# A change to a kernel

A Trainium2 kernel in raw Bass. Each change is traced through the code before it is run; then its result is given, and at the end why.

## The inputs

From the reference program:

~~~python
D_MODEL = 2048
BATCH = 1
SEQ = 256
DEPTH = 1
GRID_W = 64
CTX_LEN = 256
EPS = 1e-6
RWKV_HEADS = 16
RWKV_HEAD = 64
RWKV_DIM = RWKV_HEADS * RWKV_HEAD
DECAY_LORA = 96
AAA_LORA = 96
GATE_LORA = 256
N_DIR = 2
DECAY_SCALE = math.exp(-0.5)
LNX_EPS = 64e-5
MLA_HEADS = 16
Q_LORA = 512
KV_LORA = 512
QK_NOPE = 128
QK_ROPE = 64
V_HEAD = 128
ROPE_THETA = 10000.0
ATTN_SCALE = (QK_NOPE + QK_ROPE) ** -0.5
Q_BLOCK = 128
D_FF = 5632
CONV_W = 3
N_BRANCH = 2
RWKV_IN = 3 * RWKV_DIM + N_DIR * DECAY_LORA + N_DIR * AAA_LORA + GATE_LORA
MLA_IN = Q_LORA + KV_LORA + QK_ROPE
GATE_IN = N_BRANCH * D_MODEL
D_IN = RWKV_IN + MLA_IN + GATE_IN
RWKV_SPLITS = [RWKV_DIM, 2 * RWKV_DIM, 3 * RWKV_DIM,
               3 * RWKV_DIM + N_DIR * DECAY_LORA,
               3 * RWKV_DIM + N_DIR * (DECAY_LORA + AAA_LORA)]
DEPTH_2 = 2
D_POOL = D_MODEL // 2
D_ATTN = D_MODEL // 2
D_MIX = D_POOL + D_ATTN
POOL_WINDOWS = (2, 4, 8, 16)
N_POOL_GROUPS = len(POOL_WINDOWS)
O_POOL_V = 0
def setup_inputs(seed=0):
    out = dict(first_inputs(seed))
    for name, value in second_inputs(seed + 1).items():
        if name != "x":
            out[name + "_2"] = value
    return out
def setup_inputs(seed=0):
    import zlib
    import numpy as np
    out = dict(_drawn_inputs(seed))
    spreads = {}
    factors = {'norm_mix_pre': 4.66,
     'norm_mix_post': 8.0,
     'norm_ffn_pre': 6.715,
     'norm_ffn_post': 8.0,
     'rwkv_k_k': 46.211,
     'rwkv_k_a': 6.018,
     'rwkv_lnx_w': 38.494,
     'rwkv_lnx_b': 37.079,
     'mla_q_norm': 8.0,
     'mla_kv_norm': 8.0,
     'gate_b': 8.0,
     'ffn_conv_b': 8.0,
     'norm_w_2': 4.159,
     'pool_scale_2': 6.495,
     'q_norm_w_2': 8.0,
     'k_norm_w_2': 8.0,
     'lambda_q1_2': 3.711,
     'lambda_k1_2': 23.709,
     'lambda_k2_2': 7.969,
     'subln_w_2': 42.324}
    for name, (base, spread) in spreads.items():
        noise = np.random.default_rng([zlib.crc32(name.encode()), seed]).standard_normal(out[name].shape)
        drawn = base * np.exp(spread * noise) if base else spread * noise
        out[name] = __import__('jax').numpy.asarray(drawn.astype(out[name].dtype))
    for name, factor in factors.items():
        out[name] = (out[name] * factor).astype(out[name].dtype)
    return out
~~~

## The kernel

This version passes the check below. Parts that the changes do not touch are left out, as marked.

~~~python
from contextlib import ExitStack
import numpy as np
import concourse.bass as bass
from concourse import mybir
F32 = mybir.dt.float32
F32R = mybir.dt.float32r
ACT = mybir.ActivationFunctionType
ALU = mybir.AluOpType
AX = mybir.AxisListType
P = 128
D = 2048
DC = D // P
TOK = 256
T2 = 2 * TOK
N = 512
EPS = 1e-6
RW = 1024
LORA = 96
# ... lines 19 to 27 left out
POOL_WINDOWS = (2, 4, 8, 16)
# ... lines 29 to 36 stand in the diff
          ("rwkv", 8, 0, 0, 0), ("gate", 8, 16, 4, 3), ("rproj", 4, 8, 4, 3), ("mproj", 4, 16, 4, 3),
# ... lines 38 to 41 left out
def _bases():
# ... lines 43 to 46 left out
        c, b, d = c + n * nc_, b + n * nb, d + n * nd
# ... lines 48 to 58 stand in the diff
       ("subln", 2), ("lambda", 8)]
# ... lines 60 to 122 left out
def head_constants():
    c = np.zeros((P, HCOLS), np.float32)
    half, row = np.arange(P) // 64, np.arange(P) % 32
# ... lines 126 to 131 left out
def at(labels, label, it=0, base=0):
# ... lines 133 to 135 left out
        self.eng, self.sem, self.n = eng, sem, 0
# ... lines 137 to 140 left out
def build(nc, A, out):
    ctx = ExitStack()
    with ctx:
        def sem(name):
            return ctx.enter_context(nc.semaphore(name))
        SBUF0 = 16512
        def sb(name, shape, kb, dt=F32):
            return nc.alloc_sbuf_tensor_at(name, shape, dt, offset=SBUF0 + int(kb * 1024))
        psum = ctx.enter_context(nc.psum_tensor("psum", [P, 8, 512], F32))
        PS = [psum[:, i, :] for i in range(8)]
# ... lines 151 to 157 stand in the diff
        sc = sb("sc", [P, DC, 32], 43)
        con = sb("con", [P, CCOLS], 45)
        vec = sb("vec", [P, VCOLS], 64.75)
        mod1 = sb("mod1", [P, 96, 2], 67)
        mod2 = sb("mod2", [P, 96, 2], 67.75)
# ... lines 163 to 169 left out
        D0 = 70
# ... lines 171 to 202 left out
        cond_e = sb("cond_e", [P, 2, D], D0 + 74)
        junk_e = sb("junk_e", [P, 2, HALF], D0 + 125)
        cond_l = sb("cond_l", [P, 2, D], D0 + 121.75)
        junk_l = sb("junk_l", [P, 2, HALF], D0 + 113.75)
# ... lines 207 to 231 left out
        kk = sb("kk", [P, T2], D0 + 102)
# ... lines 233 to 249 left out
        pv2 = sb("pv2", [P, 2], D0 + 124.375)
# ... lines 251 to 285 left out
        mixhi0 = sb("mixhi0", [P, 2, T2], D0 + 96, F32R)
# ... lines 287 to 292 stand in the diff
        rs2 = sb("rs2", [P, T2], D0 + 130)
# ... lines 294 to 320 left out
        blk_free = sem("blk_free")
        ada_in = [sem(f"ada_in{i}") for i in range(ADA_RAW)]
        ada_hin = [sem(f"ada_hin{i}") for i in range(8)]
        ada_used = sem("ada_used")
        ada_out = sem("ada_out")
        ada_fin = sem("ada_fin")
        mod_ready = sem("mod_ready")
        sc_zero = sem("sc_zero")
        red_in = [sem(f"red_in{i}") for i in range(2)]
        red_done = sem("red_done")
        cond_in = sem("cond_in")
# ... lines 332 to 337 stand in the diff
        n_std = sem("n_std")
# ... lines 339 to 361 left out
        rw_in2 = sem("rw_in2")
# ... lines 363 to 412 left out
        at_dve = [sem(f"at_dve{l}") for l in range(2)]
# ... lines 414 to 424 left out
        AT_PE, AT_ACT, AT_DVE = [[], []], [[], []], [[], []]
# ... lines 426 to 458 left out
        cond_keep = nc.dram_tensor("cond_keep", (P, 2, D), F32, kind="Internal").ap()
# ... lines 460 to 462 left out
        def _(sp):
# ... lines 464 to 477 left out
            def ada_group(g):
                col = (g + 4) % ADA_HEAD * N
                for kh in range(8):
                    n = 8 * g + kh
                    if n >= 8:
                        sp.wait_ge(ada_used, n - 7)
                    sp.dma_start(ada_head[:, kh, :, :], A["w_ada"][256 * kh:256 * kh + 256, col:col + N].rearrange("(a p) n -> p a n", p=P)).then_inc(ada_hin[kh], 16)
# ... lines 485 to 489 left out
            sp.dma_start(con[:, CFIRST:CCOLS], A["consts"][:, CFIRST:CCOLS]).then_inc(const_in, 16)
# ... lines 491 to 518 left out
            with sp.Fori(0, 10) as it:
                c = C0["ffn"] + it * 48
                col, r0, r1 = sp.snap(it * N + N), sp.snap(it * N), sp.snap(it * N + 256)
# ... lines 522 to 525 left out
            for l in range(2):
# ... lines 527 to 539 left out
                with sp.Fori(0, 4) as it:
                    col = sp.snap(it * N)
                    seg(cols(A["w_out_2"][l], col), C0[f"out{l}"] + it * 16, 0, 16)
# ... lines 543 to 547 left out
# ... lines 548 to 562 stand in the diff
            pool.wait_ge(mla_dve, 8 * len(MLA_DVE))
            pool.dma_start(o_keep, oT[:, :, :]).then_inc(o_saved, 16)
            pool.dma_start(cond_e[:, :, :], A["cond"]).then_inc(cond_in, 16)
            pool.sem_inc(sh_free, 1)
# ... lines 567 to 573 stand in the diff
                        n_red = base + (2 * m + 1) * n // 16 + 4
                    pool.wait_ge(sh_done, p_ * 4 + m + 2)
                    if p_ < 4:
                        pool.dma_start(rkv[p_ * 4 + 8 + m, :, :], sh_out[:, m, :]).then_inc(sh_st[m], 16)
                    else:
                        pool.dma_start(rkv[p_ * 4 - 16 + m, :, TOK:T2], sh_out[:, m, 0:TOK]).then_inc(sh_st[m], 16)
                for m in range(4):
                    pool.wait_ge(sh_st[m], p_ * 16 + 16)
                pool.sem_inc(sh_free, 1)
                if p_ == 0:
                    pool.wait_ge(cond_ready, 2)
                    pool.dma_start(cond_keep, cond_e[:, :, :]).then_inc(cond_st, 16)
# ... lines 586 to 592 left out
            def keys_in(k0, r0):
                pool.dma_start(k_t[:, :], rkv[bass.ds(k0, 1), :, :].rearrange("o p t -> p (o t)")).then_inc(rw_in, 16)
                pool.dma_start(pv[:, 0:7], A["pvec"][bass.ds(r0, 1), :, :].rearrange("o p t -> p (o t)")).then_inc(rw_in, 16)
            def lora_in(f0):
                pool.dma_start(lw2[0:LORA, 0:2, :], A["w2"][:, :, bass.ds(f0, P)]).then_inc(rw_in, 16)
                pool.dma_start(lw2[0:LORA, 2:4, :], A["a2"][:, :, bass.ds(f0, P)]).then_inc(rw_in, 16)
            def receptance_in(r0):
                pool.dma_start(r_t[:, :], rkv[bass.ds(r0, 1), :, TOK:T2].rearrange("o p t -> p (o t)")).then_inc(rw_in, 16)
            def values_in(v0):
                pool.dma_start(v_t[:, :], rkv[bass.ds(v0, 1), :, :].rearrange("o p t -> p (o t)")).then_inc(v_in, 16)
            keys_in(8, 0)
            lora_in(0)
            receptance_in(0)
            values_in(16)
            pool.wait_ge(red_done, RED_EARLY)
            for c in range(ADA_RAW):
                ada_half("w_ada", ADA_HEAD * N, 0, 0, c)
# ... lines 610 to 638 stand in the diff
            with pool.Fori(0, 7) as it:
                pair(it, pool.snap, False)
            pair(7, int, True)
            pool.wait_ge(rw_dve, len(FIRST_DVE) + 8 * len(RW_DVE))
            pool.dma_start(pv2[:, :], A["pvec2"][8, :, :]).then_inc(rw_in2, 16)
            pool.wait_ge(rw_in, 9 * 5 * 16)
            pool.wait_ge(v_in, 8 * 16)
            pool.wait_ge(rw_in2, 8 * 2 * 16 + 16)
# ... lines 647 to 653 stand in the diff
            pool.dma_start(oT[:, :, :], o_keep).then_inc(o_in, 16)
            reduce_in(RED_EARLY + 4 + 2 * RED_GATE, RED_EARLY + 7 * RED_GATE + 4)
            pool.wait_ge(o_in, 16)
# ... lines 657 to 665 stand in the diff
            pool.wait_ge(crow_in, 16)
            for l in range(2):
# ... lines 668 to 673 left out
# ... lines 674 to 679 stand in the diff
# ... lines 680 to 686 left out
        def _(pe):
            def ada_mm(kh, src):
                for kk in range(2):
                    for nh in range(2):
                        t = 32 * (2 * kk + nh)
                        mm = pe.matmul(PS[4][t:t + 32, 0:256], sc[:, 2 * kh + kk, :], src[:, kk, nh * 256:nh * 256 + 256],
                                       start=(kh == 0), stop=(kh == 7), tile_position=(0, t))
                mm.then_inc(ada_used, 1)
            def ada_half(it, j, kh):
# ... lines 696 to 702 stand in the diff
                for m in range(2):
                    mm = pe.transpose(PS[4][:, 256 + m * P:256 + m * P + P], ada_sb[:, m * P:m * P + P], ident)
                mm.then_inc(ada_fin, 1)
# ... lines 706 to 741 left out
            def head_group(g):
                if g:
                    pe.wait_ge(mod_ready, g)
                for kh in range(8):
                    pe.wait_ge(ada_hin[kh], 16 * g + 16)
# ... lines 747 to 757 left out
            def shifts(k):
# ... lines 759 to 770 left out
            pe.wait_ge(mod_ready, ADA_HEAD)
# ... lines 772 to 855 left out
            def lora(m, k, slot):
# ... lines 857 to 902 left out
            for it in range(8):
# ... lines 904 to 910 left out
                def ada(j, *khs):
                    for kh in khs:
                        ada_half(it, j, kh)
# ... lines 914 to 1011 left out
# ... lines 1012 to 1086 stand in the diff
                    pe.wait_ge(lora_act, 4)
                for k in range(2):
# ... lines 1089 to 1109 stand in the diff
                        for h in range(2):
                            mm = pe.matmul(PS[(7, 5)[d]][HS[h], ch(i % 2)], g1t[d][HS[h], SCAN[d][i], :], state(d, i)[HS[h], :], start=True, stop=True)
                        done(mm, f"Z{d}{i}")
# ... lines 1113 to 1121 stand in the diff
                        c = SCAN[d][i] - 4
# ... lines 1123 to 1157 left out
            f1 = rows(lambda k: fhi[:, k, :], lambda k: flo[:, k, :], TOK)
            f1_up = rows(lambda k: fhi[:, k, :], lambda k: flo[:, k, :], TOK, 4)
            ud = [rows(lambda k: uhi[:, k, :], lambda k: ulo[:, k, :], TOK, b) for b in (4, 0)]
            def down(c0, lc0, g, gate_b=None):
                pe.wait_ge(u_lo, g * 4 + 4)
                free = [False, gate_b is not None and (lambda m: pe.wait_ge(blk_free, gate_b + m + 1)),
# ... lines 1164 to 1168 left out
            for it in range(10):
                c, b = C0["ffn"] + it * 48, B0["ffn"] + it * 8
                seg(c, 0, 16, b, 4, f1, False, between=lambda k: k == 3 and pe.wait_ge(blk_free, b))
# ... lines 1172 to 1188 left out
            for l in range(2):
# ... lines 1190 to 1195 left out
                T = T2 if l == 0 else TOK
# ... lines 1197 to 1221 left out
                def heads(it):
                    c, b0 = C0[f"qkv{'ab'[it]}{l}"], B0[f"qkv{'ab'[it]}{l}"]
                    def norms(k):
# ... lines 1225 to 1235 left out
                        if k in (6, 12):
                            half = k // 12
# ... lines 1238 to 1315 left out
        def _(act):
# ... lines 1317 to 1325 left out
            def ada_take(g):
                act.wait_ge(ada_used, g * 8 + 8)
                act.activation(ada_sb[:, :], PS[4][:, 0:256], ACT.Copy).then_inc(ada_out, 1)
# ... lines 1329 to 1552 left out
            for it in range(8):
# ... lines 1554 to 1593 left out
# ... lines 1594 to 1600 stand in the diff
# ... lines 1601 to 1614 left out
# ... lines 1615 to 1628 stand in the diff
# ... lines 1629 to 1631 left out
            for half, dst in enumerate((g_rwkv, g_mla)):
                for it in range(4):
                    c, d0 = C0["gate"] + half * 64 + it * 16, D1["gate"] + half * 12 + it * 3
                    if half == 0 and it == 0:
                        hi(c, (3, 4, 5, 6))
                        act.wait_ge(rw_pe, at(LAST_PE, "vr", 0, 8 * len(RW_PE) + len(FIRST_PE)))
                        act.activation(yacc[:, :], PS[7][:, 0:TOK], ACT.Sqrt, bias=C("eps", 1, 2)).then_inc(rw_act, 1)
# ... lines 1639 to 1646 left out
                    for m in range(4):
                        block_done(c + 16, d0, m, 4)
                        act.activation(dst[:, bass.ds(it * 4 + m, 1), :], PS[it % 2 * 4 + m][:, 0:TOK].unsqueeze(1), ACT.Sigmoid,
                                       bias=Vd("gate_b", it * 4 + 16 * half + m)).then_inc(blk_free, 1)
# ... lines 1651 to 1756 left out
            for l in range(2):
# ... lines 1758 to 1762 left out
                T = T2 if l == 0 else TOK
# ... lines 1764 to 1780 left out
                def heads(it):
# ... lines 1782 to 1789 left out
                    for i in range(3):
# ... lines 1791 to 1794 left out
# ... lines 1795 to 1800 stand in the diff
# ... lines 1801 to 1803 left out
# ... lines 1804 to 1809 stand in the diff
# ... lines 1810 to 1825 left out
                def attention(it, k):
                    for u in units_at(l, k, 0):
                        nk = TOK if units[u][1] < 2 else T2
                        act.wait_ge(at_dve[l], at(AT_DVE[l], f"mx{u}", it))
# ... lines 1830 to 1839 left out
                def gates(name, it):
                    for k in range(32):
# ... lines 1842 to 1846 left out
                        if it == 1 and k == 31:
                            act.wait_ge(at_dve[l], 2 * len(AT_DVE[l]))
# ... lines 1849 to 1884 left out
        def _(dve):
            own = Own(dve, dve_own)
            def lo(c0, lcs, width=N):
                for lc in lcs:
# ... lines 1889 to 1907 stand in the diff
            na, nf, nt = [0], [0], [0]
            def norm_scale(n, rs, part=1):
                dve.wait_ge(n_std, R0[n] + part)
                own.then(dve.reciprocal(rs, rs))
            def add_square(n, q, sq, acc):
# ... lines 1913 to 1915 left out
                dve.tensor_tensor(acc, sq[:, 0, :] if q == 1 else acc, sq[:, q % 2, :], ALU.add).then_inc(n_add, 1)
            def rest(T, buf, dst, upto_):
                while rest.n < upto_:
# ... lines 1919 to 1921 left out
                    dve.tensor_tensor(d[0], like(buf[:, d[2], 0:T], d[0]), d[1].bitcast(F32), ALU.subtract).then_inc(n_lo, 1)
                    rest.n += 1
            rest.n, rest.dst = 0, {}
            def modulated(T, src, buf, rs, hi_of, lo_of, after, width=N, first=None):
                for k in range(DC):
# ... lines 1927 to 1933 left out
                    dve.tensor_tensor(buf[:, i % 2, 0:T], src(k), rs[:, 0:T], ALU.mult).then_inc(n_tt, 1)
# ... lines 1935 to 1940 left out
            def gained(n, T, src, buf, rs, g, hi_of, lo_of):
                for k in range(n):
# ... lines 1943 to 1947 left out
                    dve.scalar_tensor_tensor(buf[:, 1 + i % 2, 0:T], src(k), g(k), rs[:, 0:T], ALU.mult, ALU.mult).then_inc(n_f32, 1)
                    rest.dst[i] = (lo_of(k), hi_of(k), 1 + i % 2)
                    na[0] += 1
                rest(T, buf, None, na[0])
            dve.memset(sc[:, :, :], 0.0).then_inc(sc_zero, 1)
            dve.wait_ge(const_in, 48)
# ... lines 1954 to 1960 stand in the diff
                if g == 1:
                    norm_scale(XT, nrs0[:, :])
            dve.wait_ge(mod_ready, 4)
            own.then(dve.scalar_tensor_tensor(gain[:, :, :], mod1[:, 16:32, :], 1.0, V("mix_pre", 0, 16).unsqueeze(2).to_broadcast([P, 16, 2]),
                                              ALU.add, ALU.mult))
# ... lines 1966 to 1972 stand in the diff
# ... lines 1973 to 2040 left out
            def shift(m, mu, n, dst, latents=False, src=None):
# ... lines 2042 to 2046 left out
                dve.scalar_tensor_tensor(dst, src[:, :, 1:TOK + 1], mu_keep[:, bass.ds(mu, 1)], sh_a[:, s, :], ALU.mult, ALU.add).then_inc(sh_done, 1)
# ... lines 2048 to 2053 left out
            def r_shift(it, m):
                if m == 0:
                    dve.wait_ge(sh_free, it + 5)
                shift(m, it * 4 + m, (B0["r"] + it * 4 + m + 1, it * 4 + 16 + m + 1), sh_out[:, m, 0:TOK].unsqueeze(1), True)
            def lora_shift(m):
                shift(m, 24 + m, (B0["lora"] + m + 1, 24 + m + 1), both((wl if m < 2 else al)[:, m % 2, :]))
            def lo_reduced(c, cond, junk, n, skip=0, width=N, after=N, shifts=None):
                for i in range(skip, 16):
                    lo(c, (LA + i,), after if LA + i >= 16 else width)
# ... lines 2063 to 2069 stand in the diff
                c = C0["kv"] + it * 16
# ... lines 2071 to 2088 left out
                if it:
# ... lines 2090 to 2096 stand in the diff
                if i % 2 == 0 and i < 8:
# ... lines 2098 to 2101 left out
            assert lo_reduced.n == RED_EARLY
# ... lines 2103 to 2198 left out
            for it in range(8):
# ... lines 2200 to 2233 left out
                def state(d, i):
                    c = SCAN[d][i]
# ... lines 2236 to 2245 stand in the diff
                mask_keys(0)
# ... lines 2247 to 2249 left out
                mask_keys(1)
# ... lines 2251 to 2257 stand in the diff
                level(0, 4)
# ... lines 2259 to 2262 left out
                key_unit(done, pe_at)
# ... lines 2264 to 2270 stand in the diff
                solved(1)
# ... lines 2272 to 2275 left out
                for i in range(1, 7):
# ... lines 2277 to 2279 left out
                        pe_at("al0")
# ... lines 2281 to 2287 stand in the diff
            dve.wait_ge(rw_in2, 8 * 32 + 16)
# ... lines 2289 to 2291 left out
            def split_lo(src, hi_, lo_, g, n=4):
                s = slice(n * g, n * g + n)
# ... lines 2294 to 2312 left out
            for it in range(4):
# ... lines 2314 to 2319 left out
                for m in range(4):
                    block_done(c + 8, D1["rproj"] + it * 3, m, 4)
                    n = bass.ds(it * 4 + m, 1)
                    TT(mrg[:, n, :], PS[it % 2 * 4 + m][:, 0:TOK].unsqueeze(1), g_rwkv[:, n, :], ALU.mult).then_inc(blk_free, 1)
            dve.wait_ge(blk_free, B0["mproj"])
            for it in range(4):
                c = C0["mproj"] + it * 16
# ... lines 2327 to 2333 stand in the diff
# ... lines 2334 to 2349 left out
            def residual(n, dst, src, g0, post, ready):
# ... lines 2351 to 2355 left out
                for k in range(DC):
                    if k % 4 == 0:
                        own.then(TT(src[:, k:k + 4, :], src[:, k:k + 4, :], rs[:, 0:TOK].unsqueeze(1).to_broadcast([P, 4, TOK]), ALU.mult))
# ... lines 2359 to 2365 stand in the diff
            modulated(TOK, lambda k: x1[:, k, :], nap3, nrs3, lambda k: fhi[:, k, :], lambda k: flo[:, k, :], C0["ffn0"])
# ... lines 2367 to 2401 left out
            def lo_ffn(c, lc0, n):
# ... lines 2403 to 2409 stand in the diff
                lo_ffn(c, 0, RED_FFN[it] // 2)
# ... lines 2411 to 2413 left out
                lo_ffn(c, 32, RED_FFN[it] - RED_FFN[it] // 2)
                gated(c + 48, d0 + 15, it + 1)
            for n in range(4):
# ... lines 2417 to 2421 left out
                lo(C0["ffn1"], range(4 * n + 2 + LA, 4 * n + 4 + LA))
# ... lines 2423 to 2430 stand in the diff
                    norm_scale(X2, nrs6[:, TOK:T2], 2)
# ... lines 2432 to 2442 left out
                T = T2 if l == 0 else TOK
# ... lines 2444 to 2477 left out
# ... lines 2478 to 2485 stand in the diff
                            dve.wait_ge(at_act[l], at(AT_ACT[l], f"sq{b}", it))
                            dve.wait_ge(at_pe[l], at(AT_PE[l], f"r{b // 2}", it))
# ... lines 2488 to 2512 stand in the diff
# ... lines 2513 to 2569 left out
# ... lines 2570 to 2575 stand in the diff
# ... lines 2576 to 2605 left out
def layout(x):
# ... lines 2607 to 2624 left out
    pvec2 = np.stack([fm(v).T for v in (x["rwkv_lnx_w"][0], x["rwkv_lnx_b"][0])], 2)
    pvec2 = np.concatenate([np.zeros_like(pvec2[:1]), pvec2], 0)
# ... lines 2627 to 2631 left out
    cond = np.tile(np.stack([x["c_2"].reshape(D), x["c_ctx_2"].reshape(D)])[None], (P, 1, 1))
    w_ada_2 = np.concatenate(list(x["w_ada_2"]), 1)
# ... lines 2634 to 2638 left out
    lora = lambda w: np.concatenate([w[0].transpose(1, 0, 2), np.zeros((LORA, 2, P), np.float32)], 2)
    return {"consts": constants(), "hconsts": head_constants(), "vec": vec, "pvec": pvec, "pvec2": pvec2, "cT": cT, "xT": feature_major(np.concatenate([x["ctx"][0], x["x"][0]], 0)), "ctx_2T": feature_major(x["ctx_2"][0]),
            "w_ada": x["w_ada"][0], "w_in": w_in, "w_kpe": np.ascontiguousarray(np.concatenate([kpe, kpe], 1)),
# ... lines 2642 to 2648 stand in the diff
    arrays = layout({k: np.asarray(v) for k, v in inputs.items()})
    nc = bacc.Bacc("TRN2", target_bir_lowering=False, num_devices=1)
    A = {k: nc.dram_tensor(f"in_{k}", a.shape, F32, kind="ExternalInput").ap() for k, a in arrays.items()}
    out = nc.dram_tensor("out", (P, DC, TOK), F32, kind="ExternalOutput").ap()
    build(nc, A, out)
    r = run_bass_kernel_spmd(nc, [{f"in_{k}": a for k, a in arrays.items()}], core_ids=[0])
    return np.ascontiguousarray(r.results[0]["out"].reshape(P, DC, TOK).transpose(2, 1, 0)).reshape(1, TOK, D)
~~~

## The check

Each version is built for the chip and then run in the instruction-level simulator with its race detector on. The run must end, and the outputs must be finite and agree with the reference within bounds. A version can fail by a data race, a semaphore race, a deadlock, NaN or inf, wrong values, a read of memory that it has not written, or a refusal by the build. The simulator fills memory that was never written with NaN and refuses most reads of bytes that still belong to an earlier tile. The race detector takes semaphore waits and drains, with what follows from them, as order. Queue order serves between TensorE's matmuls and transposes, except in the row-tile case below; on another engine it does not order a compute instruction's write after an earlier compute instruction's read, whatever the distance. It also counts as data races, when nothing orders them, two engines on one PSUM bank and 32-partition quadrant, reads included; two matmuls from different row tiles of one tiling mode into one bank and quadrant; and two Pool instructions in which different Q7 cores both read or both write the same 16 partitions, the cores being counted from each operand's start partition. A wait on an engine's compute instruction covers its earlier compute instructions. Most reads of SBUF or PSUM bytes last written under another tensor's name are refused, padding included.

## Change 1, to the kernel above

~~~diff
--- before.py
+++ after.py
@@ -29,8 +29,9 @@
 RAW = 4
 HL = 4
 LA = 3
-ADA_RAW = 3
+ADA_RAW = 2
 ADA_HEAD = 8
+ADA_PAIR = 2
 HALF = D // 2
 PHASES = [("ckv", 1, 16, 4, 3), ("kpe", 1, 16, 1, 0), ("cq", 1, 16, 4, 3), ("mla", 8, 8, 7, 7),
           ("kv", 4, 16, 4, 3), ("r", 2, 16, 4, 3), ("lora", 1, 16, 4, 3), ("gl", 1, 16, 2, 1),
@@ -48,11 +49,15 @@
     return chunk, block, done
 C0, B0, D1 = _bases()
 RED_FIRST = 8
-RED_KV0, RED_KV, RED_R, RED_GL, RED_GATE, RED_WOUT = 0, 16, 3, 0, 7, 8
-RED_EARLY = RED_KV0 + 3 * RED_KV + 2 * RED_R + RED_KV + RED_GL
-RED_MID = RED_EARLY + 7 * RED_GATE + 4 * RED_WOUT
-RED_ALL = 256
-RED_FFN = [11 if i < RED_ALL - RED_MID - 100 else 10 for i in range(10)]
+RED_KV, RED_R, RED_LORA, RED_GATE, RED_MPROJ, RED_WOUT = 20, 3, 16, 7, 4, 8
+RED_EARLY = 3 * RED_KV + 2 * RED_R + RED_LORA
+RED_PROJ = RED_EARLY + 7 * RED_GATE + 4 * RED_MPROJ
+RED_MID = RED_PROJ + 4 * RED_WOUT
+RED_ALL = 384
+RED_VALUES, RED_A, RED_B = 8, (8, 20, 10), (20, 20, 0)
+RED_TURN = RED_ALL - sum(RED_B)
+RED_LATE = RED_TURN - sum(RED_A) - RED_VALUES
+RED_FFN = [(RED_LATE - RED_MID) * (i + 1) // 10 - (RED_LATE - RED_MID) * i // 10 for i in range(10)]
 VEC = [("b_ada", 96), ("mix_pre", 16), ("mix_post", 16), ("ffn_pre", 16), ("ffn_post", 16), ("gate_b", 32),
        ("conv_w0", 44), ("conv_w1", 44), ("conv_w2", 44), ("conv_b", 44), ("q_norm", 4), ("kv_norm", 4),
        ("mu", 30), ("b_ada_2", 96), ("norm_2", 32), ("pool_scale", 16), ("qn_2", 2), ("kn_2", 2),
@@ -151,7 +156,7 @@
         raw = sb("raw", [P, RAW, 2, N], 0)
         whi = sb("whi", [P, HL, N], 16, F32R)
         wlo = sb("wlo", [P, HL, N], 24, F32R)
-        ada_raw = [sb(f"ada_raw{i}", [P, 2, N], kb) for i, kb in enumerate((32, 36, 60.5))]
+        ada_raw = [sb(f"ada_raw{i}", [P, 2, N], kb) for i, kb in enumerate((32, 36))]
         red_raw = [sb(f"red_raw{i}", [P, HALF], 32 + 4 * i) for i in range(2)]
         ada_head = sb("ada_head", [P, 8, 2, N], 70 + 64)
         ada_sb = sb("ada_sb", [P, 256], 40)
@@ -287,6 +292,11 @@
         mixlo0 = sb("mixlo0", [P, 2, T2], D0 + 100, F32R)
         v2 = sb("v2", [P, 4, N], D0 + 112)
         pr = sb("pr", [P, 3, 2, T2], D0 + 120)
+        red_a = [sb(f"red_a{i}", [P, HALF], D0 + 112 + 4 * i) for i in range(2)]
+        red_b = [sb(f"red_b{i}", [P, HALF], D0 + 120 + 4 * i) for i in range(2)]
+        cond_a = sb("cond_a", [P, 2, D], D0 + 80)
+        cond_b = sb("cond_b", [P, D], D0 + 112)
+        junk_1 = sb("junk_1", [P, HALF], 60.5)
         aTs = sb("aTs", [P, 2, 4, P], D0 + 132)
         sq2 = sb("sq2", [P, 4, T2], D0 + 120)
         rope2 = sb("rope2", [P, 2, TOK], D0 + 128)
@@ -332,6 +342,7 @@
         cond_ready = sem("cond_ready")
         cond_st = sem("cond_st")
         cond_in2 = sem("cond_in2")
+        cond_in3 = sem("cond_in3")
         sc_ready = sem("sc_ready")
         n_sq = sem("n_sq")
         n_mm = sem("n_mm")
@@ -548,15 +559,15 @@
         def _(pool):
             for i in range(4):
                 pool.dma_start(xT[:, 4 * i:4 * i + 4, :], A["xT"][:, 4 * i:4 * i + 4, :]).then_inc(xT_in[i], 16)
-            def reduce_in(n0, n1):
+            def reduce_in(n0, n1, bufs=red_raw):
                 for m in range(n0 // 2, n1 // 2):
                     if m >= 2:
                         pool.wait_ge(red_done, 2 * m - 2)
-                    pool.dma_start(red_raw[m % 2][:, :], A["w_adaT"][m // 2 * P:m // 2 * P + P, m % 2 * HALF:m % 2 * HALF + HALF]).then_inc(red_in[m % 2], 16)
+                    pool.dma_start(bufs[m % 2][:, :], A["w_adaT"][m // 2 * P:m // 2 * P + P, m % 2 * HALF:m % 2 * HALF + HALF]).then_inc(red_in[m % 2], 16)
             def ada_half(w, col, it, j, kh):
                 c = 8 * j + kh
                 if not isinstance(it, int) or it > 0 or c >= ADA_RAW:
-                    pool.wait_ge(ada_used, 24 * it + c - ADA_RAW + 1 + 8 * ADA_HEAD)
+                    pool.wait_ge(ada_used, 8 * ADA_PAIR * it + c - ADA_RAW + 1 + 8 * ADA_HEAD)
                 if not isinstance(it, int):
                     pool.sem_inc(pool_gate, 1)
                 pool.dma_start(ada_raw[c % ADA_RAW][:, :, :], A[w][256 * kh:256 * kh + 256, bass.ds(col, N)].rearrange("(a p) n -> p a n", p=P)).then_inc(ada_in[c % ADA_RAW], 16)
@@ -567,7 +578,7 @@
             reduce_in(0, 4)
             n_red = 4
             base = 0
-            for p_, n in enumerate((RED_KV, RED_KV, RED_KV, RED_R, RED_R, RED_KV)):
+            for p_, n in enumerate((RED_KV, RED_KV, RED_KV, RED_R, RED_R, RED_LORA)):
                 for m in range(4):
                     if p_:
                         reduce_in(n_red, base + (2 * m + 1) * n // 16 + 4)
@@ -610,29 +621,28 @@
             def pair(it, snap, last):
                 f0, r0, v1 = snap(it * P), snap(it), snap(it + 17)
                 f1, r1, k1 = snap(it * P + P), snap(it + 1), snap(it + 9)
-                cols_ = [snap(it * 2 * N + ADA_HEAD * N), snap(it * 2 * N + ADA_HEAD * N + N), snap(it * N)]
+                cols_ = [snap(it * 2 * N + ADA_HEAD * N), snap(it * 2 * N + ADA_HEAD * N + N)]
                 next_ = snap(it * 2 * N + ADA_HEAD * N + 2 * N)
                 pool.wait_ge(rw_dve, it * len(RW_DVE) + len(FIRST_DVE))
                 pool.sem_inc(pool_gate, 1)
                 def group(j, *khs):
                     for kh in khs:
-                        ada_half(("w_ada", "w_ada", "w_ada_2")[j], cols_[j], it, j, kh)
+                        ada_half("w_ada", cols_[j], it, j, kh)
                 keys_in(k1, r1)
+                group(0, 2)
+                lora_in(f1)
+                pool.dma_start(pv2[:, :], A["pvec2"][bass.ds(r0, 1), :, :].rearrange("o p t -> p (o t)")).then_inc(rw_in2, 16)
                 group(0, 3)
-                lora_in(f1)
+                receptance_in(r1)
                 group(0, 4)
-                pool.dma_start(pv2[:, :], A["pvec2"][bass.ds(r0, 1), :, :].rearrange("o p t -> p (o t)")).then_inc(rw_in2, 16)
-                receptance_in(r1)
-                group(0, 5)
                 pool.dma_start(g2s[:, :, :], A["g2"][:, bass.ds(f0, P)].rearrange("(k p) n -> p k n", p=P)).then_inc(rw_in2, 16)
-                group(0, 6, 7)
-                group(1, *range(8))
-                group(2, 0, 1, 2)
+                group(0, 5, 6, 7)
+                group(1, 0, 1)
                 pool.wait_ge(rw_dve, at(RW_DVE, "bv", it, len(FIRST_DVE)))
                 pool.sem_inc(pool_gate, 1)
                 if not last:
                     values_in(v1)
-                group(2, *range(3, 8))
+                group(1, *range(2, 8))
                 if not last:
                     for kh in range(ADA_RAW):
                         ada_half("w_ada", next_, it + 1, 0, kh)
@@ -647,7 +657,7 @@
             pool.wait_ge(rw_dve, RW_END)
             pool.wait_ge(s_lo, 4)
             pool.dma_start(cond_l[:, :, :], cond_keep).then_inc(cond_in2, 16)
-            pool.wait_ge(ada_used, 8 * (ADA_HEAD + 24))
+            pool.wait_ge(ada_used, 8 * (ADA_HEAD + 8 * ADA_PAIR))
             pool.wait_ge(w_used, C0["gate"] + 8)
             reduce_in(RED_EARLY, RED_EARLY + 4 + 2 * RED_GATE)
             pool.wait_ge(cond_in2, 16)
@@ -657,9 +667,9 @@
             pool.wait_ge(s_lo, 4 + 8)
             pool.dma_start(x1[:, :, :], A["xT"][:, :, TOK:T2]).then_inc(x1_in, 16)
             pool.wait_ge(x1_in, 16)
-            reduce_in(RED_EARLY + 7 * RED_GATE + 4, RED_ALL)
+            reduce_in(RED_EARLY + 7 * RED_GATE + 4, RED_LATE)
             pool.wait_ge(u_lo, 44)
-            pool.wait_ge(red_done, RED_ALL)
+            pool.wait_ge(red_done, RED_LATE)
             pool.dma_start(xall[:, :, 0:TOK], A["ctx_2T"]).then_inc(crow_in, 16)
             pool.dma_start(hcon[:, :], A["hconsts"]).then_inc(hcon_in, 16)
             pool.wait_ge(hcon_in, 16)
@@ -674,6 +684,15 @@
                 pool.wait_ge(n_lo, (3 + l) * DC + 8)
                 pool.dma_start(pw[:, :, :, :], A["pool_w"][l].rearrange("g (k p) n -> p g k n", p=P)).then_inc(pw_in, 16)
                 pool.wait_ge(pw_in, 16 * l + 16)
+                if l == 0:
+                    pool.dma_start(cond_a[:, :, :], cond_keep).then_inc(cond_in3, 16)
+                    reduce_in(RED_LATE, RED_TURN, red_a)
+                    pool.wait_ge(cond_in3, 16)
+                    pool.wait_ge(at_dve[0], len(AT_DVE[0]))
+                    pool.wait_ge(red_done, RED_TURN)
+                    pool.dma_start(cond_b[:, :], cond_keep[:, 0, :]).then_inc(cond_in3, 16)
+                    reduce_in(RED_TURN, RED_ALL, red_b)
+                    pool.wait_ge(cond_in3, 32)
                 pool.wait_ge(at_dve[l], 2 * len(AT_DVE[l]))
                 if l == 0:
                     pool.dma_start(xall[:, :, :], x2_keep).then_inc(x2_in, 16)
@@ -696,7 +715,7 @@
                 c = 8 * j + kh
                 pe.wait_ge(ada_in[c % ADA_RAW], it * 128 + (c // ADA_RAW + 1) * 16)
                 if kh == 0:
-                    pe.wait_ge(mod_ready, it * 3 + ADA_HEAD + j)
+                    pe.wait_ge(mod_ready, it * ADA_PAIR + ADA_HEAD + j)
                 ada_mm(kh, ada_raw[c % ADA_RAW])
             def ada_final(g):
                 pe.wait_ge(ada_out, g + 1)
@@ -1012,75 +1031,66 @@
                 chunk_pairs(done, 1)
                 pe.wait_ge(v_in, it * 16 + 16)
                 turn(v_t, "trv")
-                ada(0, 0)
                 if it == 0:
                     pe.wait_ge(rw_dve, at(FIRST_DVE, "I0"))
                 level_b(0, 1)
                 act_at("v")
                 turn(a_s[0], "ta0")
-                ada(0, 1)
+                ada(0, 0)
                 level_b(1, 1)
                 level_xy(0, 1)
                 act_at("ta0")
                 turn(b_s[0], "tb0")
-                ada(0, 2)
                 level_xy(1, 1)
                 dve_at("ar0")
                 from_keys(1)
-                ada(0, 3)
+                ada(0, 1)
                 level_b(0, 2)
                 act_at("tb0")
                 done(pe.matmul(PS[7][:, 0:TOK], bmean, yacc[:, :], start=True, stop=True), "mn")
                 level_b(1, 2)
-                ada(0, 4)
                 level_xy(0, 2)
                 dve_at("ce")
                 turn(k_s[0], "tk0")
-                ada(0, 5)
+                ada(0, 2)
                 level_xy(1, 2)
                 act_at("tk0")
                 done(pe.matmul(PS[7][:, 0:TOK], bmean, fin[:, 1, :], start=True, stop=True), "vr")
-                ada(0, 6)
                 level_b(0, 3)
                 def kn_ready():
                     act_at("sq")
                     dve_at("ar1")
                 key_norms(done, kn_ready)
-                ada(0, 7)
+                ada(0, 3)
                 level_b(1, 3)
                 act_at("sd")
                 turn(a_s[1], "ta1")
-                ada_final(it * 3 + ADA_HEAD)
                 level_xy(0, 3)
                 act_at("ta1")
                 turn(b_s[1], "tb1")
                 lora_rows(done, "w0", lambda: pe.wait_ge(rw_in, it * 80 + 160))
-                ada(1, 0)
                 level_xy(1, 3)
-                ada(1, 1)
+                ada(0, 4)
                 level_b_values(4, 0)
                 lora_rows(done, "w1", lambda: act_at("kn"))
-                ada(1, 2)
                 level_b(1, 4)
                 lora_rows(done, "a0", lambda: act_at("w0"))
                 level_xy(0, 4)
-                ada(1, 3)
+                ada(0, 5)
                 act_at("P10")
                 turn(k_s[1], "tk1")
                 level_xy(1, 4)
-                ada(1, 4)
                 lora_rows(done, "a1", lambda: act_at("w1"))
-                ada(1, 5)
+                ada(0, 6)
                 level_b_values(5, 1)
                 key_norms_out(done, act_at)
-                ada(1, 6)
                 last_y_b()
-                ada(1, 7)
-                ada_final(it * 3 + ADA_HEAD + 1)
+                ada(0, 7)
+                ada_final(it * ADA_PAIR + ADA_HEAD)
                 act_at("a1")
                 done(pe.matmul(PS[6][:, 0:TOK], bones, bonus[:, :], start=True, stop=True), "bon")
                 level_xy(1, 5)
-                ada(2, 0)
+                ada(1, 0)
                 dve_at("kk")
                 pe.wait_ge(rw_in2, it * 32 + 32)
                 if it == 0:
@@ -1089,21 +1099,21 @@
                     mm = pe.matmul(PS[5][:, 0:TOK], g2s[:, k, :], gl[:, k, :], start=(k == 0), stop=(k == 1))
                 done(mm, "g")
                 solve(0)
-                ada(2, 1)
+                ada(1, 1)
                 solve(1)
-                ada(2, 2)
+                ada(1, 2)
                 dve_at("W0")
                 act_at("WU0")
                 chunk_steps(0)
-                ada(2, 3)
+                ada(1, 3)
                 dve_at("W1")
                 act_at("WU1")
                 chunk_outputs(0)
                 done(chunk_outputs(1), "Q")
-                ada(2, 4)
+                ada(1, 4)
                 dve_at("GH0")
                 chunk_steps(1)
-                ada(2, 5)
+                ada(1, 5)
                 for i in range(1, 7):
                     for d in range(2):
                         dve_at(f"GH{d}" if i == 1 else f"Z{d}{i - 1}")
@@ -1113,9 +1123,9 @@
                     if i == 1:
                         chunk_pairs(done, 0)
                     if i in (1, 3):
-                        ada(2, 5 + (i + 1) // 2)
+                        ada(1, 5 + (i + 1) // 2)
                     if i == 6:
-                        ada_final(it * 3 + ADA_HEAD + 2)
+                        ada_final(it * ADA_PAIR + ADA_HEAD + 1)
                 dve_at("Z16")
                 for i in range(4, 8):
                     for d in range(2):
@@ -1594,7 +1604,6 @@
                 pe_at("vr")
                 done(act.activation(yacc[:, :], PS[7][:, 0:TOK], ACT.Sqrt, bias=C("eps", 1, 2)), "sd")
                 key_root(done, pe_at)
-                ada_take(it * 3 + ADA_HEAD)
                 a_turned(1)
                 x_out(0, 3)
                 y_out(0, 3)
@@ -1615,14 +1624,14 @@
                 decays(done, 0, dve_at)
                 values_out(1)
                 y_out(0, 5)
-                ada_take(it * 3 + ADA_HEAD + 1)
+                ada_take(it * ADA_PAIR + ADA_HEAD)
                 y_out(1, 5)
                 pe_at("g")
                 done(act.activation(gsb[:, :], PS[5][:, 0:TOK], ACT.Copy), "gs")
                 decays(done, 1, dve_at)
                 solved(0)
                 solved(1)
-                ada_take(it * 3 + ADA_HEAD + 2)
+                ada_take(it * ADA_PAIR + ADA_HEAD + 1)
                 pe_at("YZ")
                 done(act.activation(yacc[:, :].rearrange("p (b e c) -> p b e c", e=2, c=CH), psum[:, 2:4, 0:P].rearrange("p e (b c) -> p b e c", c=CH), ACT.Copy), "yc")
                 dve_at("Z16")
@@ -1795,6 +1804,8 @@
                         else:
                             if l:
                                 act.wait_ge(at_dve[l], at(AT_DVE[l], "z", it))
+                            elif it:
+                                act.wait_ge(red_done, RED_ALL)
                             squares(range(4))
                             hi(c, range(32 + LA, 41))
                             squares((4, 5))
@@ -1804,6 +1815,8 @@
                             act.wait_ge(at_pe[l], at(AT_PE[l], "n7", it))
                             done(act.activation(rs2[:, :], PS[5][:, :], ACT.Sqrt, bias=C("eps", 0, 1), scale=1.0 / 64))
                             hi(c, range(48, 48 + LA))
+                        if l == 0 and it == 0 and i == 2:
+                            act.wait_ge(red_done, RED_TURN)
                         for m in range(4):
                             block_done(c + 16 * i + 16, d0 + 3 * i, m, 4)
                             ts = slice(t0 if i == 0 else 0, T2)
@@ -1889,19 +1902,20 @@
                     dve.wait_ge(w_hi, c0 + lc + 1)
                     dve.tensor_tensor(wlo[:, lc % HL, 0:width], raw[:, (lc // 2) % RAW, lc % 2, 0:width],
                                       whi[:, lc % HL, 0:width].bitcast(F32), ALU.subtract).then_inc(w_lo, 1)
-            def reduced(n, cond, junk, acc=None):
+            def reduced(n, cond, junk, raw_=red_raw):
                 m, j = n // 2, n % 2
+                b, half = m // 2, slice(m % 2 * HALF, m % 2 * HALF + HALF)
                 dve.wait_ge(red_in[m % 2], 16 * (m // 2) + 16)
-                if n >= 2:
-                    dve.wait_ge(red_done, n - 1)
-                b = m // 2 + 32
-                acc = mod2[:, b, j:j + 1] if acc is None else acc[:, j:j + 1]
-                dve.tensor_tensor_reduce(junk[:, n % 2, :], red_raw[m % 2][:, :], cond[:, j, m % 2 * HALF:m % 2 * HALF + HALF], 1.0,
+                if n >= len(junk):
+                    dve.wait_ge(red_done, n - len(junk) + 1)
+                acc = mod2[:, b, j:j + 1]
+                dve.tensor_tensor_reduce(junk[n % len(junk)], raw_[m % 2][:, :], cond[j][:, half], 1.0,
                                          acc if m % 2 else V("b_ada_2", b), ALU.mult, ALU.add, acc).then_inc(red_done, 1)
-            def ada_bias(g, mod, bias, n, cond):
+            both_of = lambda buf: [buf[:, 0, :], buf[:, 1, :]]
+            def ada_bias(g, mod, bias, n):
                 dve.wait_ge(ada_fin, g + 1)
                 turned_ = PS[4][:, 256:512].rearrange("p (m q r) -> p q m r", q=4, r=32)
-                part = lambda kk: turned_[:, 2 * kk:2 * kk + 2, :, 2 * cond:2 * cond + 2]
+                part = lambda kk: turned_[:, 2 * kk:2 * kk + 2, :, 0:2]
                 dst = mod[:, n:n + 4, :].rearrange("p (h m) j -> p h m j", m=2)
                 own.then(dve.tensor_tensor(dst, part(0), V(bias, n, 4).rearrange("p (h m) -> p h m", m=2).unsqueeze(3).to_broadcast([P, 2, 2, 2]), ALU.add))
                 dve.tensor_tensor(dst, dst, part(1), ALU.add).then_inc(mod_ready, 1)
@@ -1954,7 +1968,7 @@
             dve.tensor_scalar(mu_keep[:, :], V("mu", 0, 30), -1.0, 1.0, ALU.mult, ALU.add)
             dve.tensor_scalar(mu_half[:, :], V("mu", 0, 30), 0.5, None, ALU.mult)
             for g in range(4):
-                ada_bias(g, mod1, "b_ada", 16 + 4 * g, 0)
+                ada_bias(g, mod1, "b_ada", 16 + 4 * g)
                 if g == 0:
                     for q in range(1, DC):
                         add_square(XT, q, nsq0, nacc0[:, :])
@@ -1966,7 +1980,7 @@
             c = C0["ckv"]
             def shift_in(k):
                 if k % 4 == 0:
-                    ada_bias(4 + k // 4, mod1, "b_ada", k, 0)
+                    ada_bias(4 + k // 4, mod1, "b_ada", k)
                     dve.wait_ge(mod_ready, 5 + k // 4)
                 if k == 0:
                     lo(c, range(LA))
@@ -2063,7 +2077,7 @@
                     if shifts and i % 2 == 1 and i < 8:
                         shifts(i // 2)
                     for _ in range((i - skip + 1) * n // (16 - skip) - (i - skip) * n // (16 - skip)):
-                        reduced(lo_reduced.n, cond, junk)
+                        reduced(lo_reduced.n, both_of(cond), both_of(junk))
                         lo_reduced.n += 1
             lo_reduced.n = 0
             for it in range(4):
@@ -2090,7 +2104,7 @@
                     lo_reduced(c, cond_e, junk_e, RED_KV, 4 if it == 1 else 0, shifts=(lambda m: kv_shift(it - 1, m)) if it > 1 else None)
             for it in range(2):
                 lo_reduced(C0["r"] + it * 16, cond_e, junk_e, RED_R, shifts=lambda m: r_shift(0, m) if it else kv_shift(3, m))
-            lo_reduced(C0["lora"], cond_e, junk_e, RED_KV, after=256, shifts=lambda m: r_shift(1, m))
+            lo_reduced(C0["lora"], cond_e, junk_e, RED_LORA, after=256, shifts=lambda m: r_shift(1, m))
             c = C0["gl"]
             for i in range(16):
                 lo(c, (LA + i,), N if LA + i >= 16 else 256)
@@ -2236,10 +2250,7 @@
                     pe_at(f"Z{d}{i}")
                     done(STT(zs[d][:, i + 1, :], PS[(7, 5)[d]][:, (i % 2) * CH:(i % 2) * CH + CH], dec[d][:, c:c + 1], hd[d][:, c, :], ALU.mult, ALU.add), f"Z{d}{i}")
                 def ada(j):
-                    if j < 2:
-                        ada_bias(it * 3 + ADA_HEAD + j, mod1, "b_ada", it * 8 + 4 * ADA_HEAD + 4 * j, 0)
-                    else:
-                        ada_bias(it * 3 + ADA_HEAD + j, mod2, "b_ada_2", it * 4, 1)
+                    ada_bias(it * ADA_PAIR + ADA_HEAD + j, mod1, "b_ada", it * 8 + 4 * ADA_HEAD + 4 * j)
                 start_inverse(1)
                 level(0, 1)
                 level(1, 1)
@@ -2251,7 +2262,6 @@
                 level(0, 3)
                 level(1, 3)
                 key_inverse(done, act_at)
-                ada(0)
                 dve.wait_ge(rw_in2, it * 32 + 32)
                 normed(done, act_at, it)
                 sums(done, 0, act_at)
@@ -2264,7 +2274,7 @@
                 level(1, 5)
                 pe_at("bon")
                 done(TT(bv[:, :], PS[6][:, 0:TOK], v_t[:, TOK:T2], ALU.mult), "bv")
-                ada(1)
+                ada(0)
                 bonus_keys(done)
                 scaled(done, 0, act_at)
                 solved(0)
@@ -2281,7 +2291,7 @@
                     else:
                         inverse_step(own.then if i < 6 else lambda ins: done(ins, "I0"), 0, i - 2)
                 scaled_r(done)
-                ada(2)
+                ada(1)
             last_done = lambda ins, label: (ins.then_inc(rw_dve, 1), dve.wait_ge(rw_dve, at(LAST_DVE, label, 0, 8 * len(RW_DVE) + len(FIRST_DVE))))
             centred(last_done, lambda n: dve.wait_ge(rw_pe, at(LAST_PE, n, 0, 8 * len(RW_PE) + len(FIRST_PE))))
             lo(C0["gate"], (3, 4, 5, 6))
@@ -2327,7 +2337,12 @@
                 lo(c, range(LA, 8))
                 if it:
                     split_lo(mrg, mhi, mlo, it - 1)
-                lo(c, range(8, 16 + LA))
+                for i in range(8, 16):
+                    lo(c, (i,))
+                    if i % 2:
+                        reduced(lo_reduced.n, both_of(cond_l), [junk_1[:, :]])
+                        lo_reduced.n += 1
+                lo(c, range(16, 16 + LA))
                 for m in range(4):
                     block_done(c + 16, D1["mproj"] + it * 3, m, 4)
                     n = bass.ds(it * 4 + m, 1)
@@ -2359,7 +2374,7 @@
                     STT(dst(k), src[:, k, :], cf[:, k:k + 1], x1[:, k, :], ALU.mult, ALU.add).then_inc(x1_done, 1)
             def gains(mod, s, g, n=DC):
                 own.then(STT(gain[:, :, :], mod[:, s:s + DC, :], 1.0, g.unsqueeze(2).to_broadcast([P, DC, 2]), ALU.add, ALU.mult))
-            dve.wait_ge(mod_ready, ADA_HEAD + 24)
+            dve.wait_ge(mod_ready, ADA_HEAD + 8 * ADA_PAIR)
             residual(WO, lambda k: x1[:, k, :], wo, 32, "mix_post", lambda: dve.wait_ge(x1_in, 16))
             gains(mod1, 64, V("ffn_pre", 0, 16))
             norm_scale(X1, nrs3[:, :])
@@ -2403,7 +2418,7 @@
                 for i in range(4):
                     lo(c, range(lc0 + 4 * i + LA, lc0 + 4 * i + 4 + LA))
                     for _ in range((i + 1) * n // 3 - i * n // 3 if i < 3 else 0):
-                        reduced(lo_reduced.n, cond_l, junk_l)
+                        reduced(lo_reduced.n, both_of(cond_l), both_of(junk_l))
                         lo_reduced.n += 1
             for it in range(10):
                 c, d0 = C0["ffn"] + it * 48, D1["ffn"] + it * 18
@@ -2423,8 +2438,11 @@
                 add_up(C0["ffn1"], 0, D1["ffn1"], n)
             dve.wait_ge(dn_free, 176)
             residual(YF, lambda k: xall[:, k, TOK:T2], yffn, 80, "ffn_post", None)
-            dve.wait_ge(red_done, RED_ALL)
+            assert lo_reduced.n == RED_LATE
+            dve.wait_ge(red_done, RED_LATE)
             for l in range(2):
+                if l == 1:
+                    dve.wait_ge(red_done, RED_ALL)
                 gains(mod2, 48 * l + 16, V("norm_2", 16 * l, 16))
                 if l == 0:
                     norm_scale(X2, nrs6[:, 0:TOK])
@@ -2478,8 +2496,16 @@
                 def done(ins, label, it):
                     ins.then_inc(at_dve[l], 1)
                     dve.wait_ge(at_dve[l], at(AT_DVE[l], label, it))
+                def late(n):
+                    for _ in range(n):
+                        if lo_reduced.n < RED_TURN:
+                            reduced(lo_reduced.n, both_of(cond_a), [junk_1[:, :]], red_a)
+                        else:
+                            reduced(lo_reduced.n, [cond_b[:, :], cond_a[:, 1, :]], [junk_1[:, :]], red_b)
+                        lo_reduced.n += 1
                 def heads(it):
                     c = C0[f"qkv{'ab'[it]}{l}"]
+                    late_n = (RED_A, RED_B)[it] if l == 0 else (0, 0, 0)
                     def ropes(bs):
                         for b in bs:
                             g = V("qn_2" if b < 4 else "kn_2", l)
@@ -2488,25 +2514,32 @@
                             own.then(STT(rope2[:, 0, :], qk[:, b, TOK:T2], g, cos, ALU.mult, ALU.mult))
                             own.then(TT(rope2[:, 1, :], PS[(4, 6, 7, 4)[b // 2]][:, b % 2 * TOK:b % 2 * TOK + TOK], sin, ALU.mult))
                             done(TT(qk[:, b, TOK:T2], rope2[:, 0, :], rope2[:, 1, :], ALU.add), f"t{b}", it)
+                    if l == 0 and it:
+                        dve.wait_ge(cond_in3, 32)
                     for i in range(16):
                         lo(c, (LA + i,))
                         if it == 0:
                             pool_steps(1, i)
+                        late((i + 1) * late_n[0] // 16 - i * late_n[0] // 16)
                     if it == 0:
                         for i in range(2):
                             t = TS(rotw[:, i, :], rot, V(("qn_2", "kn_2")[i], l), None, ALU.mult)
                         t.then_inc(rotw_ok, 1)
                     if l:
                         done(dve.memset(sq2[:, :, 0:TOK], 0.0), "z", it)
-                    lo(c, range(16 + LA, 32 + LA))
+                    for i in range(16):
+                        lo(c, (16 + LA + i,))
+                        late((i + 1) * late_n[1] // 16 - i * late_n[1] // 16)
                     if l == 0 and it == 0:
                         dve.wait_ge(lam_e, 1)
                         for i in range(2):
                             own.then(TT(lam[:, 4 + i:5 + i], lam[:, 2 * i:2 * i + 1], lam[:, 2 * i + 1:2 * i + 2], ALU.subtract))
                             own.then(TS(lam[:, 4 + i:5 + i], lam[:, 4 + i:5 + i], LAM_INIT[i], None, ALU.add))
-                    lo(c, range(32 + LA, 41))
-                    ropes((0, 1, 2))
-                    lo(c, range(41, 45))
+                    for i in range(32 + LA, 45):
+                        lo(c, (i,))
+                        late(late_n[2] // 10)
+                        if i == 40:
+                            ropes((0, 1, 2))
                     ropes((3, 4, 5))
                     lo(c, range(45, 48))
                     ropes((6, 7))
@@ -2570,6 +2603,10 @@
                 for i in range(16):
                     lo(C0[f"poolv{l}"] + 16, (LA + i,))
                     pool_steps(0, i)
+                    if l == 0 and i == 8:
+                        dve.wait_ge(cond_in3, 16)
+                    if l == 0 and i >= 8:
+                        late(RED_VALUES // 8)
                 heads(0)
                 dve.wait_ge(pm_done, 8 * l + 8)
                 gates("poolg", 0)
@@ -2642,7 +2679,7 @@
             "w_uq": np.ascontiguousarray(uq), "w_ukv": np.ascontiguousarray(ukv), "w2": lora(x["rwkv_w2"]), "a2": lora(x["rwkv_a2"]),
             "g2": x["rwkv_g2"][0], "w_rwkv_proj": x["w_rwkv_proj"][0], "w_mla_proj": x["w_mla_proj"][0], "w_out": x["w_out"][0],
             "w_gate": x["ffn_w_gate"][0], "w_val": x["ffn_w_val"][0], "w_down": x["ffn_w_down"][0],
-            "w_ada_2": np.ascontiguousarray(w_ada_2[:, :8 * N]), "w_adaT": np.ascontiguousarray(w_ada_2[:, 8 * N:].T), "cond": cond, "w_in_2": x["w_in_2"], "pool_w": x["pool_w_2"], "w_out_2": x["w_out_2"]}
+            "w_adaT": np.ascontiguousarray(w_ada_2.T), "cond": cond, "w_in_2": x["w_in_2"], "pool_w": x["pool_w_2"], "w_out_2": x["w_out_2"]}
 def kernel(**inputs):
     import concourse.bacc as bacc
     from concourse.bass_utils import run_bass_kernel_spmd
~~~

### Trace

1. The diff in order.
- ADA_RAW goes from 3 to 2, ADA_PAIR = 2 is new, and the RED_ constants are redone.
- `ada_raw[2]` goes. `red_a`, `red_b`, `cond_a`, `cond_b`, `junk_1` and semaphore `cond_in3` arrive.
- Pool: `reduce_in` takes buffers, `ada_half` counts with 16 per pair, and `pair` has two column groups in a new order. The bound becomes RED_LATE, and late reductions run in layer 0.
- PE: `ada` calls are respread and PS[4] group numbers change.
- ACT: one `ada_take` per pair is removed, and two waits on `red_done` are added.
- DVE: `reduced` takes lists, block 32 becomes block 0, one `ada` is removed, `mproj` gains reductions, `late` is new, and the final waits change.
- Host: `w_adaT` holds all columns and `w_ada_2` goes.

2. Constants. RED_EARLY = 60+6+16 = 82. RED_PROJ = 82+49+16 = 147. RED_MID = 147+32 = 179. RED_TURN = 384-40 = 344. RED_LATE = 344-38-8 = 298. RED_FFN sums to 119, and 179+119 = 298, so the assert can hold. `late` does 8+38 = 46 (298 to 344), then 40 (to 384).

3. ada slots. Does two-deep rotation count correctly? `ada_half` waits for 16*it + c - 1 + 64. For it=0, c=2 that is 65, the end of c=0. For it=3, c=9 it is 120, the end of c=7 (64+48+8). PE waits `it * 128 + (c // 2 + 1) * 16`, with eight loads per slot per pair. The preload of c=0,1 meets `group(0, 2)`. The last drain is 8*24 = 192 = 64+128, so the counts close.

4. Does the new `pair` order deadlock? `lora_in` needs ada(0,0), `receptance_in` ada(0,1) and `g2s` ada(0,2). PE waits for 160+80*it at `lora_rows "w0"`, after ada(0,3). c=10 is issued after "bv", which needs PE's "bon". PE issues "bon" before ada(1,2). That order is satisfiable. `pv2` moves one ada step earlier, but the pair's opening `rw_dve` wait covers the previous pair's DVE reads.

5. PS[4]. ada_final(2it+8) stands where the middle group's stood, with `ada_take` and DVE `ada(0)` at the matching places. ada(1,0) waits for `mod_ready` 2it+9, which DVE gives after "bon". ACT waits for `ada_used` at 8g+8 = 72+16*it, which ada(0,7) gives. The bank's read is behind `mod_ready`, so PE does not meet DVE there.

6. `reduced` itself. n=383 gives m=191, b=95, the last of mod2's 96 blocks. `w_adaT` now has 12288 rows. With one junk buffer the wait is `red_done >= n`; with two it is n-1, which covers the accumulator written by n-2. The accumulator starts from `V("b_ada_2", b)` when m is even. Layer 0 uses blocks 0 to 47, n < 192, before RED_LATE. Layer 1 waits for RED_ALL. This holds.

7. `junk_1` covers 60.5 to 64.5 KB, the removed `ada_raw2`, below `vec` at 64.75. Its reuse comes after all ada work. `red_a` (D0+112 to 120) and `red_b` (D0+120 to 128) sit under `v2` and `pr`/`sq2`. The ACT waits for RED_TURN and RED_ALL guard the first writes there. `cond_b` over `red_a` is loaded after `red_done` RED_TURN and the first half's DVE count. Some neighbours' lines are left out.

8. Now the supply of reductions in the middle. Pool issues `reduce_in(RED_EARLY, RED_EARLY + 4 + 2 * RED_GATE)`, 82 to 100, m=41..49. It then issues `reduce_in(..., RED_EARLY + 7 * RED_GATE + 4)`, 100 to 135, m=50..66. The last wait is 130, and the gates bring DVE to 82+49 = 131, so it passes. Next comes `pool.wait_ge(s_lo, 4 + 8)`, then x1, then `reduce_in(135, 298)`, which starts at m=67.

9. Demand. Before the change no reduction stood in the mproj loop. Now each trip calls `reduced` at i=9, 11, 13, 15. By the constants trip 0 takes n = 131, 132, 133, 134. n=131 is m=65, and n=132 and 133 are m=66. n=134 is m=67 and waits for red_in[1] at 16*33+16 = 544. Odd m from 1 to 65 gives 33 loads, 528. So DVE waits for a DMA that Pool issues only after s_lo reaches 12.

10. Can s_lo reach 12 before mproj trip 0? Pool's earlier `wait_ge(s_lo, 4)` stands before oT is reloaded, so those four come from splitting the RWKV output. What remains is oT, 16 chunks, and `mrg`. With `n=4` in `split_lo`, oT gives 4 and mrg gives 4, if each call increments once: 4+4+4 = 12. The mrg calls start with `if it: split_lo(mrg, mhi, mlo, it - 1)` inside this same DVE loop, the first in trip 1. On that count s_lo is at most 8 in trip 0.

11. The increment inside `split_lo` and the calls for oT are left out. Two increments per call would give 12 after oT and remove the cycle. However, 8 RWKV chunks in four calls suit the optional n=2, which favours one increment per call. The Pool bound also still ends at 7 gates + 4 and never uses RED_PROJ, so only n up to 133 is prefetched for sixteen new consumers.

12. Could another instruction break the cycle? DVE's queue is FIFO by the Trainium skill's tensor engine page, so the mrg split of trip 1 cannot pass the blocked `wait_ge`. Pool's loads past m=66 are all behind the s_lo wait. PE and ACT then stall for w_lo chunks.

13. Weighing. Slots, PSUM order and block numbering close. The middle supply does not: DVE waits at n=134 for red_in, Pool waits for s_lo 12, and the missing s_lo counts are later in DVE's own order. If the unseen split counts are as inferred, this happens on every schedule, ahead of any possible overlap in the late buffers. The forecast is a deadlock.

Verdict before the run: it deadlocks (chance of passing: 22 in 100).

### Result

The version passed the check. It also gave the right result on a Trainium2 chip.

## Why change 1 passed

A near version failed with a data race:

~~~text
RaceCondition: Single-core race (core 0)
WRITE(sq2_225) without proper synchronization with prior op READ(red_b0_219) which is DVE instruction #3820, but this WRITE is only synchronized with DVE instructions through #3813.
[cut]
~~~

From that version to this one:

~~~diff
--- before.py
+++ after.py
@@ -1805,4 +1805,6 @@
                             if l:
                                 act.wait_ge(at_dve[l], at(AT_DVE[l], "z", it))
+                            elif it:
+                                act.wait_ge(red_done, RED_ALL)
                             squares(range(4))
                             hi(c, range(32 + LA, 41))
@@ -1814,6 +1816,6 @@
                             done(act.activation(rs2[:, :], PS[5][:, :], ACT.Sqrt, bias=C("eps", 0, 1), scale=1.0 / 64))
                             hi(c, range(48, 48 + LA))
-                        if l == 0 and i == 2:
-                            act.wait_ge(red_done, (RED_TURN, RED_ALL)[it])
+                        if l == 0 and it == 0 and i == 2:
+                            act.wait_ge(red_done, RED_TURN)
                         for m in range(4):
                             block_done(c + 16 * i + 16, d0 + 3 * i, m, 4)
~~~

The easiest place to break is the reuse of D0+120 to D0+128 in layer 0. `red_b` is two 4 KiB buffers there, and `sq2`, `[P, 4, T2]`, covers the same 8 KiB. In the second half DVE reads `red_b` in `late` while ACT's `squares(range(4))` writes `sq2`. The line that orders them is `elif it: act.wait_ge(red_done, RED_ALL)`, placed before the squares.

The near version had this wait only at `i == 2`, after the squares. Its message names exactly this pair: WRITE(sq2) against READ(red_b0) by DVE #3820, with order only through #3813. The rule comes from the message: the write needs a wait that covers the last reader.

The earlier wait makes no cycle. `RED_B = (20, 20, 0)` finishes all 40 reductions by chunk 16 + LA + 15 = 34, and ACT waits just before `hi(c, range(32 + LA, 41))`, which starts at 35. It also covers `cond_b` under `v2`, which is written later. In the first half `red_a` under `v2` is held by `red_done` RED_TURN at `i == 2`, while `red_b` is loaded only after `at_dve[0]` has counted that half.

The trace in hindsight. Steps 10 and 11 went wrong. The demand count in step 9 is right: n=134 needs m=67, issued after `pool.wait_ge(s_lo, 4 + 8)`. The claim that "s_lo is at most 8 in trip 0" rested on taking `n=4` for the oT calls, which were not printed, and on counting mrg in the 12.

The printed evidence leaned the other way. RWKV has 8 chunks and gives 4, so oT's 16 chunks at the same rate give 8, which is the written `4 + 8`. The pass shows that s_lo reaches 12 without any mrg split: n=134 stands in trip 0, ahead of the first one, and its load is behind that wait. Step 11 noted that two increments per call would remove the cycle, yet preferred n=2 for RWKV with one increment per call. That guess is the same rate, one per two chunks, and the step did not try it on oT, where it gives 8. The pass refutes the conclusion, and with it the stall of PE and ACT in step 12 and the statement in step 13 that the middle supply does not close. Step 12 is right that the loads past m=66 are behind the s_lo wait.

Step 7 named the two ACT waits and `sq2` over `red_b`, but did not set the RED_ALL wait against the position of `squares`, nor test it for a cycle against `RED_B`. That was the riskiest place.

To carry over. When a scratch buffer is laid under another tensor, place the reader-done wait ahead of the first write by any engine, then check that the reader's last use needs nothing issued after that wait. Do not rest a deadlock on an unprinted increment rate when the printed thresholds suggest another.
